# A change to a kernel

A Trainium2 kernel in Tile. Each change is traced through the code before it is run; then its result is given, and at the end why.

## The inputs

From the reference program:

~~~python
D_MODEL = 1024
BATCH = 1
SEQ = 512
DEPTH = 2
N_META = 16
CHUNK = 64
PAD = CHUNK - N_META
D_FF = 2816
EPS = 1e-6
N_MIXERS = 2
N_RET = (DEPTH + 1) // 2
N_GLA = DEPTH // 2
RET_HEADS = 4
RET_DK = D_MODEL // RET_HEADS
RET_DV = 2 * D_MODEL // RET_HEADS
RET_IN = 2 * D_MODEL + 4 * D_MODEL
ROPE_BASE = 10000.0
GLA_HEADS = 4
GLA_DK = D_MODEL // 2 // GLA_HEADS
GLA_DV = D_MODEL // GLA_HEADS
GLA_RANK = 16
GLA_TAU = 16.0
GLA_HK = GLA_HEADS * GLA_DK
GLA_HV = GLA_HEADS * GLA_DV
GLA_IN = 2 * GLA_HK + 2 * GLA_HV + GLA_RANK
kernel_name = "hybrid_retnet_gla_macaron_meta"
_drawn_inputs = setup_inputs
def setup_inputs(seed: int = 0) -> dict:
    key = jax.random.key(seed)
    ks = jax.random.split(key, 20)
    nrm = lambda k, shape, fan_in: jax.random.normal(k, shape, jnp.float32) * (fan_in ** -0.5)
    gain = lambda k, shape: 1.0 + 0.01 * jax.random.normal(k, shape, jnp.float32)
    return {
        "x": jax.random.normal(ks[0], (BATCH, SEQ, D_MODEL), jnp.float32),
        "meta_tokens": jax.random.normal(ks[1], (N_META, D_MODEL), jnp.float32),
        "norm_ffn1": gain(ks[2], (DEPTH, D_MODEL)),
        "ffn1_w_in": nrm(ks[3], (DEPTH, D_MODEL, 2 * D_FF), D_MODEL),
        "ffn1_w_out": nrm(ks[4], (DEPTH, D_FF, D_MODEL), D_FF),
        "norm_mix": gain(ks[5], (DEPTH, D_MODEL)),
        "norm_ffn2": gain(ks[6], (DEPTH, D_MODEL)),
        "ffn2_w_in": nrm(ks[7], (DEPTH, D_MODEL, 2 * D_FF), D_MODEL),
        "ffn2_w_out": nrm(ks[8], (DEPTH, D_FF, D_MODEL), D_FF),
        "ret_w_in": nrm(ks[9], (N_RET, D_MODEL, RET_IN), D_MODEL),
        "ret_head_norm": gain(ks[10], (N_RET, RET_HEADS, RET_DV)),
        "ret_w_out": nrm(ks[11], (N_RET, RET_HEADS * RET_DV, D_MODEL), RET_HEADS * RET_DV),
        "gla_w_in": nrm(ks[12], (N_GLA, D_MODEL, GLA_IN), D_MODEL),
        "gla_w_gate": nrm(ks[13], (N_GLA, GLA_RANK, GLA_HK), GLA_RANK),
        "gla_b_gate": 0.1 * jax.random.normal(ks[14], (N_GLA, GLA_HK), jnp.float32),
        "gla_head_norm": gain(ks[15], (N_GLA, GLA_HEADS, GLA_DV)),
        "gla_w_out": nrm(ks[16], (N_GLA, GLA_HV, D_MODEL), GLA_HV),
        "final_norm": gain(ks[17], (D_MODEL,)),
    }
def setup_inputs(seed=0):
    import zlib
    import numpy as np
    out = dict(_drawn_inputs(seed))
    spreads = {}
    factors = {'norm_ffn1': 6.463,
     'norm_mix': 3.266,
     'norm_ffn2': 26.076,
     'ret_head_norm': 31.301,
     'gla_b_gate': 3.061,
     'gla_head_norm': 64.0,
     'final_norm': 32.907}
    for name, (base, spread) in spreads.items():
        noise = np.random.default_rng([zlib.crc32(name.encode()), seed]).standard_normal(out[name].shape)
        drawn = base * np.exp(spread * noise) if base else spread * noise
        out[name] = __import__('jax').numpy.asarray(drawn.astype(out[name].dtype))
    for name, factor in factors.items():
        out[name] = (out[name] * factor).astype(out[name].dtype)
    return out
~~~

## The kernel

This version passes the check below. Parts that the changes do not touch are left out, as marked.

~~~python
import collections
from contextlib import ExitStack
import numpy as np
import concourse.bass as bass
import concourse.tile as tile
from concourse import mybir
from concourse._compat import with_exitstack
F32 = mybir.dt.float32
F32R = mybir.dt.float32r
I32 = mybir.dt.int32
AF = mybir.ActivationFunctionType
ALU = mybir.AluOpType
P = 128
D = 1024
KD = D // P
NM = 16
T = 528
EPS = 1e-6
NF = 22
GROUPS = ((0, 4), (4, 6), (6, 10), (10, 14), (14, 18), (18, 22))
HALVES = ((0, 264), (264, 528))
# ... lines 22 to 31 stand in the diff
AHEAD = 5
G_F1, G_MIX, G_F2, G_FIN, G_RH, G_GH, G_BG = 0, 16, 32, 48, 56, 72, 80
NG = 84
class Weights:
    UNIT = ("a11", "s2", "s1", "s3", "a12", "s4", "a22")
    FIRST = ("s2", "s1", "a11", "s3", "a12", "s4", "a22")
    def __init__(self, tc, ctx, raw_bufs=4, bufs=7):
        self.nc = tc.nc
        self.raw_pool = ctx.enter_context(tc.tile_pool(name="wraw", bufs=raw_bufs))
        self.pool = ctx.enter_context(tc.tile_pool(name="wsplit", bufs=bufs))
        self.raw_bufs, self.bufs = raw_bufs, bufs
        self.chunks, self.raw = [], {}
        self.plan, self.parts, self.sums = [], {}, {}
        self.loaded = self.done = self.split = self.taken = 0
        self.live = set()
        self.sum_pool = None
    def add(self, key, ap):
        n = ap.shape[1]
        c = len(self.chunks)
# ... lines 51 to 57 stand in the diff
            if q == "s3":
                between()
            self.plan.append((key + (q,), c, q, PW, {"s4": c, "a22": c + 1}.get(q)))
    def _load(self):
        while self.loaded < min(self.done + self.raw_bufs, len(self.chunks)):
            ap = self.chunks[self.loaded]
            t = self.raw_pool.tile([P, CW], F32, tag="raw", name=f"raw{self.loaded}")
# ... lines 65 to 68 left out
        V = self.nc.vector
# ... lines 70 to 75 left out
            a, b, op = {"s1": ("a21", "a22", V.tensor_add), "s2": ("s1", "a11", V.tensor_sub),
                        "s3": ("a11", "a21", V.tensor_sub), "s4": ("a12", "s2", V.tensor_sub)}[q]
# ... lines 78 to 90 left out
            hi = self.pool.tile([P, PW], F32R, tag="hi", name=f"whi{i}")
# ... lines 92 to 101 left out
        bufs = self.raw_bufs
# ... lines 103 to 105 left out
    def get(self, key):
        i = self.taken
        assert self.plan[i][0] == key, (self.plan[i][0], key)
        n = 1
        while len(key) == len(self.plan[i][0]) and i + n < len(self.plan) and self.plan[i + n][0] == key:
            n += 1
        self.taken += n
        self.live.update(range(i, i + n))
        self._split(i + n)
        return [(j,) + self.parts.pop(j) for j in range(i, i + n)]
    @staticmethod
    def at(w, c):
        _, hi, lo = w[c // PW]
        c %= PW
        return hi[:, c:c + P], lo[:, c:c + P]
    def fetch(self, ahead=AHEAD):
        self._split(self.taken + ahead)
    def free(self, w):
        self.live.difference_update(j for j, _, _ in w)
@with_exitstack
def trunk(ctx, tc, a):
    nc = tc.nc
    V, S, G = nc.vector, nc.scalar, nc.gpsimd
    const = ctx.enter_context(tc.tile_pool(name="const", bufs=1))
    resid = ctx.enter_context(tc.tile_pool(name="resid", bufs=1))
    upool = ctx.enter_context(tc.tile_pool(name="upool", bufs=1))
    tmp = ctx.enter_context(tc.tile_pool(name="tmp", bufs=2))
    acc = ctx.enter_context(tc.tile_pool(name="acc", bufs=2, space=bass.MemoryType.PSUM))
    W = Weights(tc, ctx)
    def plan_ffn(w_in, w_out, layer, which):
        def out(gi, ds):
            f0, f1 = GROUPS[gi]
            for d in ds:
                W.add((which, layer, "o", gi, d), w_out[layer, d, :, f0 * P:f1 * P])
        for gi, (f0, f1) in enumerate(GROUPS):
# ... lines 141 to 147 left out
            for f in range(f0, f1, 2):
                for s, o in (("g", 0), ("u", NF)):
                    mine, ds = ds[:per], ds[per:]
# ... lines 151 to 153 left out
                    out(gi - 1, mine[per // 2:])
        out(len(GROUPS) - 1, range(KD))
    def plan_ro(h):
        for dp in range(4):
            W.add(("ro", h, dp), a["ret_o"][h, dp])
    def plan_ret():
# ... lines 160 to 173 stand in the diff
        for p in range(2):
            for h in (2 * p, 2 * p + 1):
                W.add(("gq", h), a["gla_in"][h])
                if h == 0:
                    W.add(("gw",), a["gla_gate"])
                W.add(("gk", h), a["gla_in"][4 + h])
# ... lines 180 to 200 left out
    gains = const.tile([P, NG], F32, name="gains")
# ... lines 202 to 211 left out
    ones = const.tile([P, P], F32, name="ones")
# ... lines 213 to 215 left out
    uh = [upool.tile([P, T], F32R, tag=f"uh{d}", name=f"uh{d}") for d in range(KD)]
    ul = [upool.tile([P, T], F32R, tag=f"ul{d}", name=f"ul{d}") for d in range(KD)]
    rb = upool.tile([P, T], F32, tag="rb", name="rb")
    rc = upool.tile([P, 8], F32, tag="rc", name="rc")
    count = [0]
    pend = collections.deque()
    def later(n, fn):
        pend.append([n, fn])
    def hook():
        W.fetch()
        if pend:
            pend[0][0] -= 1
            if pend[0][0] <= 0:
                pend.popleft()[1]()
    def drain_pending():
        while pend:
            pend.popleft()[1]()
    def mm3(ps, lh, ll, rh, rl, start, stop, **kw):
        nc.tensor.matmul(ps, lhsT=lh, rhs=rh, start=start, stop=False, **kw)
        nc.tensor.matmul(ps, lhsT=lh, rhs=rl, start=False, stop=False, **kw)
        nc.tensor.matmul(ps, lhsT=ll, rhs=rh, start=False, stop=stop, **kw)
    other = {}
    def psum_pool(banks):
        count[0] += 1
        other["banks"], other["turn"] = banks, 0
        return tc.tile_pool(name=f"psum{count[0]}", bufs=1, space=bass.MemoryType.PSUM)
    def acc_tile(name):
        other["turn"] += 1
        if other["banks"] == 2 and other["turn"] % 3 == 0:
            return other["pool"].tile([P, 2, 512], F32, tag="acc", name=name)
        return acc.tile([P, 2, 512], F32, tag="acc", name=name)
    def bank(name):
        return other["pool"].tile([P, 512], F32, tag="bank", name=name, bufs=other["banks"])
    def proj(ps_out, w, off, nk, xh, xl, rng):
        for k in range(nk):
            mm3(ps_out, *W.at(w, off + k * P),
                xh[k][:, rng[0]:rng[1]], xl[k][:, rng[0]:rng[1]], k == 0, k == nk - 1)
# ... lines 253 to 278 stand in the diff
        t0 = min(b[0] for b in by)
        sq = tmp.tile([P, T], F32, tag="sqa", name=f"sqa_{name}", bufs=1)
        def scaled(d):
            g = gains[:, gcol + d:gcol + d + 1]
            split_scaled(uh[d][:, t0:], ul[d][:, t0:], x[d][:, t0:], g)
# ... lines 284 to 287 left out
                t = tmp.tile([P, T], F32, tag="sg", name=f"sq_{name}_{d}")
# ... lines 289 to 299 left out
        def stats():
            st = bank(f"st_{name}")
            col, first = 0, True
            cols = []
            for b0, w, nb, _ in by:
                for j in range(nb):
                    nc.tensor.matmul(st[:w, col + j:col + j + 1], lhsT=sq[:, b0 + j * w:b0 + (j + 1) * w],
                                     rhs=ones[:, 0:1], start=first, stop=b0 == by[-1][0] and j == nb - 1,
                                     skip_group_check=True)
# ... lines 309 to 317 stand in the diff
                n = m // nb
                V.tensor_tensor(dg[:w, b0:b0 + m].rearrange("p (j t) -> p j t", j=nb),
                                ident[:w, :n].unsqueeze(1).broadcast_to([w, nb, n]),
                                r.unsqueeze(2).broadcast_to([w, nb, n]), ALU.mult)
            def spread():
                for b0, w, nb, m in by:
                    bc = bank(f"bc_{name}_{b0}")
                    nc.tensor.matmul(bc[:, :m], lhsT=ones[:w, :], rhs=dg[:w, b0:b0 + m], start=True, stop=True)
                    S.copy(rb[:, b0:b0 + m], bc[:, :m])
            later(2, spread)
        feed.scaled, feed.squared, feed.gcol = scaled, squared, gcol
        return feed
    def split_scaled(hi, lo, src, by_row):
        S.activation(hi, src, AF.Copy, scale=by_row)
        V.scalar_tensor_tensor(lo, src, by_row, hi.bitcast(F32), ALU.mult, ALU.subtract)
    def pair(t, halves):
# ... lines 334 to 339 stand in the diff
        wd = a1 - a0
        with tc.tile_pool(name=f"h_{me}", bufs=10) as hp, tc.tile_pool(name=f"t_{me}", bufs=1) as tp, \
                tc.tile_pool(name=f"s_{me}", bufs=4) as sp, psum_pool(4) as pp:
            W.sum_pool = sp
            other["pool"] = pp
            th = [tp.tile([P, 4, 264], F32R, tag=f"th{k}", name=f"th{me}{k}") for k in range(4)]
            tl = [tp.tile([P, 4, 264], F32R, tag=f"tl{k}", name=f"tl{me}{k}") for k in range(4)]
            def hidden(f, hh, hl, up):
                hh.append(hp.tile([P, T], F32R, tag="hh", name=f"hh{me}{f}"))
                hl.append(hp.tile([P, T], F32R, tag="hl", name=f"hl{me}{f}"))
                split(hh[-1][:, a0:], hl[-1][:, a0:], up[:, a0:])
            def tiles(s, f):
                return tmp.tile([P, T], F32, tag={"g": "sg", "u": "hf"}[s], name=f"{s}{me}{f}")
            normed = [None] * KD
            def norm(k):
                normed[k] = hp.tile([P, T], F32, tag=("hh", "hl")[k // 4], name=f"un{me}{k}")
                V.scalar_tensor_tensor(normed[k][:, a0:], x[k][:, a0:], gains[:, gcol + k:gcol + k + 1], rb[:, a0:],
# ... lines 357 to 408 stand in the diff
                    V.tensor_mul(view(sg), o, view(rb))
                S.activation(sg[:, a0:], sg[:, a0:], AF.Silu)
                for o, view in outs["u"]:
                    V.tensor_mul(view(up), o, view(rb))
                V.tensor_mul(up[:, a0:], up[:, a0:], sg[:, a0:])
                hidden(f, hh, hl, up)
# ... lines 415 to 417 left out
            for gi, (f0, f1) in enumerate(GROUPS):
                hh, hl = [], []
                for f in range(f0, f1 if gi == 0 else f0):
                    ps, outs = {}, {}
                    for s in "gu":
# ... lines 423 to 436 left out
                        if (s, f) == (("g", 1) if late else ("u", 0)):
                            drain_pending()
# ... lines 439 to 449 left out
                for f in range(f0, f0 if gi == 0 else f1, 2):
                    sg, up = [], []
                    for s in "gu":
                        res = [tiles(s, f + i) for i in range(2)]
                        mine, todo = todo[:per], todo[per:]
                        def done(i, hf, a_, b_):
                            o = res[i][:, halves[hf][0]:halves[hf][1]]
                            if s == "g":
                                if a_ is None:
                                    S.activation(o, b_, AF.Silu)
                                else:
                                    V.tensor_add(o, a_, b_)
                                    S.activation(o, o, AF.Silu)
                            else:
                                g = sg[i][:, halves[hf][0]:halves[hf][1]]
                                if a_ is None:
                                    V.tensor_mul(o, b_, g)
# ... lines 467 to 473 stand in the diff
                            sg = res
                        else:
                            for i in range(2):
                                hidden(f + i, hh, hl, res[i])
                key = lambda d, gi=gi: (which, layer, "o", gi, d)
                if gi < len(GROUPS) - 1:
# ... lines 480 to 484 left out
    def out_steps(name, key, hh, hl, halves, scale, feed, per=1):
        nk, wd = len(hh), width(halves)
# ... lines 487 to 503 left out
        for st in out_steps(*args, **kw):
            st()
    def out_last(key, hh, hl, halves, scale):
        nk, wd = len(hh), width(halves)
        tail = 6
        sqa = [upool.tile([P, T], F32, tag=f"ul{hf}", name=f"sqf{hf}") for hf in range(2)]
        ws, ps, xg = {}, {}, {}
        out_a = a["out"].rearrange("(d p) t -> p d t", p=P)
        def evac(d, hf):
# ... lines 513 to 516 left out
            else:
                t = tmp.tile([P, T], F32, tag="hf", name=f"sqf{hf}_{d}")
                S.activation(t[:, :wd], x[d][:, r0:r1], AF.Square)
                if (d, hf) == (KD - 1, 1):
                    return t
                V.tensor_add(sqa[hf][:, :wd], sqa[hf][:, :wd], t[:, :wd])
        def gained(d):
# ... lines 524 to 530 stand in the diff
                for i in range(2):
                    d = 2 * q + i
                    V.scalar_tensor_tensor(y[:, i * wd:(i + 1) * wd], x[d][:, r0:r1], gains[:, G_FIN + d:G_FIN + d + 1], bc[:, :wd],
                                           ALU.mult, ALU.mult)
                nc.sync.dma_start(out_a[:, 2 * q:2 * q + 2, :], y.rearrange("p (b t) -> p b t", b=2))
        for d in range(KD):
# ... lines 537 to 542 left out
            for hf, (r0, r1) in enumerate(halves[:len(ps[d])]):
                proj(ps[d][hf], ws[d], 0, nk, hh, hl, (r0, r1))
                if hf == 1:
                    W.free(ws[d])
                hook()
            for hf in range(1 if d >= KD - tail else 2):
# ... lines 549 to 555 stand in the diff
            proj(ps[d][1], ws[d], 0, nk, hh, hl, (r0, r1))
            W.free(ws[d])
            hook()
            last = evac(d, 1)
            gained(d)
        drain_pending()
        drain_pending()
        yt = [acc_tile(f"yt{j}") for j in range(2)]
        def turn(d):
            for j in range(2):
                nc.tensor.transpose(yt[j][:, d // 4, (d % 4) * P:(d % 4 + 1) * P], xg[d][:, j * P:(j + 1) * P], ident)
        for d in range(KD - 2):
            turn(d)
        st = bank("st_fb")
        for i, sq in enumerate((sqa[1], last)):
            for j in range(2):
                nc.tensor.matmul(st[:, j:j + 1], lhsT=sq[:, j * P:(j + 1) * P], rhs=ones[:, 0:1],
# ... lines 573 to 581 stand in the diff
                ys = (tmp.tile([P, T], F32, tag="hf", name=f"yb{j}{b}") if j else
                      upool.tile([P, T], F32, tag=f"ul{6 + b}", name=f"yb{j}{b}"))[:, :512]
                if j == 0:
                    S.activation(ys, yt[j][:, b, :], AF.Copy, scale=r[:, j:j + 1])
                else:
# ... lines 587 to 602 stand in the diff
                        w = W.get(("rqk", (0 if s == "q" else 8) + 2 * h + m))
                        ps.append(acc_tile(f"p{s}{h}{m}"))
                        for hf, r in enumerate(HALVES):
                            proj(ps[m][:, hf, :264], w, 0, KD, uh, ul, r)
# ... lines 607 to 617 stand in the diff
                        V.tensor_mul(pair(pa, HALVES), ps[0][:, :, :264], pair(tab[:, ca, :], HALVES))
                        V.tensor_mul(pair(pb, HALVES), ps[1][:, :, :264], pair(tab[:, cb, :], HALVES))
# ... lines 620 to 654 stand in the diff
                        for m in range(2):
                            kh, kl = qk["k", m]
                            qh, ql = qk["q", m]
# ... lines 658 to 725 stand in the diff
            other["pool"] = pp
            masks = gp.tile([P, 7, P], I32, tag="masks", name="masks")
            nc.sync.dma_start(masks, a["lmask"])
            zh = gp.tile([P, T], F32R, tag="goh00", name="zh")
# ... lines 730 to 764 left out
            def qk_done(t, ps):
                kind, h = t[0], t[1] if len(t) > 1 else 0
                if kind == "gz":
                    drain_pending()
                    z = tmp.tile([P, T], F32, tag="hf", name="gz")
# ... lines 770 to 786 left out
            def levels(p, filler):
# ... lines 788 to 833 left out
                PF = [gp.tile([P, 2, 1280], F32R, tag=f"PF{i}", name=f"PF{i}{p}") for i in range(2)]
# ... lines 835 to 884 left out
                                    hold["ps"] = acc_tile(f"gv{p}{j}{m}")
# ... lines 886 to 895 left out
                def turn(jt):
                    t0, c = (0, 4) if jt == 0 else (NM + (jt - 1) * P, jt - 1)
                    tv = bank(f"tv{p}{jt}")
                    for j in range(2):
                        for m in range(2):
                            nc.tensor.transpose(tv[:, (2 * j + m) * P:(2 * j + m + 1) * P], vt[j, m][:, t0:t0 + P], ident)
                    split_scaled(pr["v"][0][:, jt, :], pr["v"][1][:, jt, :], tv, rc[:, c:c + 1])
# ... lines 903 to 924 left out
            def pv(p, j):
# ... lines 926 to 929 left out
                for m in range(2):
# ... lines 931 to 934 left out
                    for n, (jt, Pt, src, dst) in enumerate(todo):
                        mm3(po[:, m, dst], vh[:, jt, c], vl[:, jt, c], Pt[0][:, j, src], Pt[1][:, j, src],
                            n == 0, n == len(todo) - 1)
                ob = gp.tile([P, 2, 512], F32, tag="Pd", name=f"gob{h}")
                V.tensor_copy(ob, po)
                s2 = tmp.tile([P, T], F32, tag="sg", name=f"gs2{h}")
                s1 = tmp.tile([P, T], F32, tag="sqa", name=f"gs1{h}", bufs=1)
# ... lines 942 to 948 stand in the diff
                        V.scalar_tensor_tensor(t[:, :512], ob[:, m, :], gc, bc, ALU.mult, ALU.mult)
                        V.tensor_mul(t[:, :512], t[:, :512], pr["sg"][j, m])
                        if p == 0:
                            oh = gp.tile([P, T], F32R, tag=f"goh{j}{m}", name=f"goh{h}{m}")
                            ol = gp.tile([P, T], F32R, tag=f"gol{j}{m}", name=f"gol{h}{m}")
                        else:
                            if m == 0:
                                both = gp.tile([P, 4, T], F32R, tag=("A", "v0")[j], name=f"gohl{h}")
                            oh, ol = both[:, 2 * m, :], both[:, 2 * m + 1, :]
# ... lines 958 to 964 stand in the diff
            proj_tiles([("gz",), ("gq", 0)], qk_done)
            gates()
            proj_tiles([("gk", 0), ("gq", 1), ("gk", 1)], qk_done)
            def out_step(dp):
                og = pairs[0]["og"]
# ... lines 970 to 1036 left out
    rope = np.zeros((RH, 2, P, 2, T), f32)
# ... lines 1038 to 1061 left out
    ro = f["ret_w_out"][0].reshape(4, 4, P, 4, 2, P)
# ... lines 1063 to 1070 left out
    go = f["gla_w_out"][0].reshape(2, 4, P, 4, 2, P)
# ... lines 1072 to 1093 left out
~~~

## The check

Each version is built for the chip and then run in the instruction-level simulator with its race detector on. The run must end, and the outputs must be finite and agree with the reference within bounds. A version can fail by a data race, a semaphore race, a deadlock, NaN or inf, wrong values, a read of memory that it has not written, or a refusal by the build. The simulator fills memory that was never written with NaN and refuses most reads of bytes that still belong to an earlier tile. Tile gives a tile its slot at its first write; tiles of one tag take their slots in the order in which the code first writes them, while other ready work may be reordered; a deadlock over slots is found when the kernel is built.

## Change 1, to the kernel above

~~~diff
--- before.py
+++ after.py
@@ -22,10 +22,11 @@
 GHALVES = ((0, 272), (272, 528))
 XHALVES = ((16, 272), (272, 528))
 RH, RDV = 4, 512
-JT = 112
-JW = (112, 112, 112, 112, 80)
-CUT = 112
-BY_JT = ((0, 112, 4, 448), (448, 80, 1, 80))
+NJ = 5
+JW = (128, 128, 128, 128, 16)
+PO = (0, 528, 928, 1200, 1344, 1360)
+RB = 2
+BY_JT = ((0, 128, 4, 512), (512, 16, 1, 16))
 BY_P = ((16, 128, 4, 512), (0, 128, 1, 16))
 CW = 1024
 PW = 512
@@ -51,7 +52,7 @@
         self.chunks.append(ap)
         for o in range(0, n, PW):
             self.plan.append((key, c, o, min(PW, n - o), o + PW >= n))
-    def add_unit(self, key, ap1, ap2, order, between):
+    def add_unit(self, key, ap1, ap2, order, between=lambda: None):
         c = len(self.chunks)
         self.chunks += [ap1, ap2]
         for q in order:
@@ -160,14 +161,19 @@
         for h in range(RH):
             for j in (2 * h, 2 * h + 1):
                 W.add(("rqk", j), a["ret_in"][j])
-            if h in (1, 2):
-                plan_ro(h - 1)
             for j in (8 + 2 * h, 8 + 2 * h + 1):
                 W.add(("rqk", j), a["ret_in"][j])
+            if h:
+                plan_ro(h - 1)
             for s, o in (("rv", 16), ("rg", 32)):
-                for m in range(4):
-                    W.add((s, h, m), a["ret_in"][o + 4 * h + m])
-        plan_ro(RH - 2)
+                for m in range(0, 4, 2):
+                    c = o + 4 * h + m
+                    if h == 0 and s == "rv":
+                        W.add((s, h, m), a["ret_in"][c])
+                        W.add((s, h, m + 1), a["ret_in"][c + 1])
+                    else:
+                        W.add_unit((s, h, m), a["ret_in"][c], a["ret_in"][c + 1],
+                                   W.FIRST if h == 0 and m == 0 else W.UNIT)
         plan_ro(RH - 1)
     def plan_gla():
         W.add(("gz",), a["gla_in"][24])
@@ -253,26 +259,28 @@
     def split(hi, lo, src):
         S.copy(hi, src)
         V.tensor_sub(lo, src, hi.bitcast(F32))
-    def rsqrt_rows(sq, n, width, name, finish):
-        w = 88 if n == 264 else 128
+    def rsqrt_rows(sq, parts, width, name, finish):
+        n = sq.shape[1]
+        np_ = n // parts
+        w = 88 if n % 264 == 0 else 128
         nj = n // w
         st = bank(f"st_{name}")
         for j in range(nj):
             nc.tensor.matmul(st[:w, j:j + 1], lhsT=sq[:, j * w:(j + 1) * w], rhs=ones[:, 0:1],
                              start=(j == 0), stop=(j == nj - 1), skip_group_check=True)
-        ms = tmp.tile([P, 4], F32, tag="ms", name=f"ms_{name}")
+        ms = tmp.tile([P, 8], F32, tag="ms", name=f"ms_{name}")
         V.tensor_scalar(ms[:w, :nj], st[:w, :nj], 1.0 / width, EPS, ALU.mult, ALU.add)
-        r = tmp.tile([P, 4], F32, tag="r", name=f"r_{name}")
+        r = tmp.tile([P, 8], F32, tag="r", name=f"r_{name}")
         G.tensor_tensor(r[:w, :nj], ms[:w, :nj], half_neg[:w, :nj], ALU.pow)
-        dg = tmp.tile([P, 512], F32, tag="dg", name=f"dg_{name}", bufs=1)
+        dg = tmp.tile([P, T], F32, tag="hf", name=f"dg_{name}")
         V.tensor_tensor(dg[:w, :n].rearrange("p (j t) -> p j t", j=nj),
                         ident[:w, :w].unsqueeze(1).broadcast_to([w, nj, w]),
                         r[:w, :nj].unsqueeze(2).broadcast_to([w, nj, w]), ALU.mult)
-        def spread():
-            bc = bank(f"bc_{name}")
-            nc.tensor.matmul(bc[:, :n], lhsT=ones[:w, :], rhs=dg[:w, :n], start=True, stop=True)
-            finish(bc)
-        return spread
+        def spread(q):
+            bc = bank(f"bc_{name}{q}")
+            nc.tensor.matmul(bc[:, :np_], lhsT=ones[:w, :], rhs=dg[:w, q * np_:(q + 1) * np_], start=True, stop=True)
+            finish(bc, q)
+        return [lambda q=q: spread(q) for q in range(parts)]
     def enter(gcol, by, lag=1):
         count[0] += 1
         name = f"n{count[0]}"
@@ -309,9 +317,9 @@
                     first = False
                 cols.append(col)
                 col += nb
-            dg = tmp.tile([P, T], F32, tag="dg", name=f"dg_{name}", bufs=1)
+            dg = tmp.tile([P, T], F32, tag="hf", name=f"dg_{name}")
             for (b0, w, nb, m), c in zip(by, cols):
-                ms = tmp.tile([P, 4], F32, tag="ms", name=f"ms_{name}{c}")
+                ms = tmp.tile([P, 8], F32, tag="ms", name=f"ms_{name}{c}")
                 V.tensor_scalar(ms[:w, :nb], st[:w, c:c + nb], 1.0 / D, EPS, ALU.mult, ALU.add)
                 r = rc[:w, c:c + nb]
                 G.tensor_tensor(r, ms[:w, :nb], half_neg[:w, :nb], ALU.pow)
@@ -334,6 +342,55 @@
         return t[:, halves[0][0]:halves[1][1]].rearrange("p (b t) -> p b t", b=2)
     def width(halves):
         return halves[0][1] - halves[0][0]
+    def t_sums(pool, name, th, tl, halves, k, u1, u2):
+        (a0, a1), (b0, b1) = halves
+        wd = a1 - a0
+        t = pool.tile([P, 4, 264], F32, tag="su", name=f"tt{name}{k}")
+        V.tensor_sub(t[:, 0, :wd], u1[:, b0:b1], u1[:, a0:a1])
+        V.tensor_sub(t[:, 1, :wd], u2[:, b0:b1], t[:, 0, :wd])
+        V.tensor_sub(t[:, 2, :wd], u2[:, b0:b1], u1[:, b0:b1])
+        V.tensor_sub(t[:, 3, :wd], u2[:, a0:a1], t[:, 1, :wd])
+        split(th[k][:, :, :wd], tl[k][:, :, :wd], t[:, :, :wd])
+    def unit(key, name, first, halves, th, tl, pool, mid, done):
+        wd = width(halves)
+        ps = {b: bank(f"{b}{name}")[:, :wd] for b in "XYZ"[:min(3, other["banks"])]}
+        if "Z" not in ps:
+            ps["Z"] = acc_tile(f"Z{name}")[:, 0, :wd]
+        su = pool.tile([P, 4, 264], F32, tag="su", name=f"su{name}")
+        s1, s5, u2, u3 = (su[:, i, :wd] for i in range(4))
+        started = set()
+        def quarter(q, into, what):
+            w = W.get(key + (q,))
+            for k in range(4):
+                if what[0] == "t":
+                    i = int(what[1]) - 1
+                    rh, rl = th[k][:, i, :wd], tl[k][:, i, :wd]
+                else:
+                    kk = k + 4 * (int(what[1]) - 1)
+                    r0, r1 = halves[int(what[2]) - 1]
+                    rh, rl = uh[kk][:, r0:r1], ul[kk][:, r0:r1]
+                mm3(ps[into], *W.at(w, k * P), rh, rl, k == 0 and into not in started, k == 3, skip_group_check=True)
+            started.add(into)
+            W.free(w)
+            hook()
+        for q in (W.FIRST if first else W.UNIT)[:3]:
+            quarter(q, *{"a11": ("X", "b11"), "s2": ("Y", "t2"), "s1": ("Z", "t1")}[q])
+            if q == "a11":
+                S.copy(s1, ps["X"])
+            elif q == "s1":
+                S.copy(s5, ps["Z"])
+            if q == ("a11" if first else "s2"):
+                V.tensor_add(u2, ps["Y"], s1)
+        mid()
+        quarter("s3", "Y", "t3")
+        V.tensor_add(u3, ps["Y"], s1)
+        quarter("a12", "X", "b21")
+        done(0, 0, None, ps["X"])
+        quarter("s4", "Z", "b22")
+        done(0, 1, ps["Z"], u2)
+        done(1, 1, u3, s5)
+        quarter("a22", "Y", "t4")
+        done(1, 0, ps["Y"], s1)
     def ffn(which, layer, halves, gcol, feed, late=False):
         me = f"{which}{layer}"
         (a0, a1), (b0, b1) = halves
@@ -357,52 +414,9 @@
                                        ALU.mult, ALU.mult)
                 return normed[k]
             def sums(k):
-                u1, u2 = norm(k), norm(k + 4)
-                t = tp.tile([P, 4, 264], F32, tag="tt", name=f"tt{me}{k}")
-                V.tensor_sub(t[:, 0, :wd], u1[:, b0:b1], u1[:, a0:a1])
-                V.tensor_sub(t[:, 1, :wd], u2[:, b0:b1], t[:, 0, :wd])
-                V.tensor_sub(t[:, 2, :wd], u2[:, b0:b1], u1[:, b0:b1])
-                V.tensor_sub(t[:, 3, :wd], u2[:, a0:a1], t[:, 1, :wd])
-                split(th[k][:, :, :wd], tl[k][:, :, :wd], t[:, :, :wd])
+                t_sums(tp, me, th, tl, halves, k, norm(k), norm(k + 4))
             def renorm(k, r0, r1):
                 split(uh[k][:, r0:r1], ul[k][:, r0:r1], normed[k][:, r0:r1])
-            def unit(s, f, first, mid, done):
-                ps = {b: bank(f"{b}{me}{s}{f}")[:, :wd] for b in "XYZ"}
-                su = tp.tile([P, 4, 264], F32, tag="su", name=f"su{me}{s}{f}")
-                s1, s5, u2, u3 = (su[:, i, :wd] for i in range(4))
-                started = set()
-                def quarter(q, into, what):
-                    w = W.get((which, layer, s, f, q))
-                    for k in range(4):
-                        if what[0] == "t":
-                            i = int(what[1]) - 1
-                            rh, rl = th[k][:, i, :wd], tl[k][:, i, :wd]
-                        else:
-                            kk = k + 4 * (int(what[1]) - 1)
-                            r0, r1 = halves[int(what[2]) - 1]
-                            rh, rl = uh[kk][:, r0:r1], ul[kk][:, r0:r1]
-                        mm3(ps[into], *W.at(w, k * P), rh, rl, k == 0 and into not in started, k == 3, skip_group_check=True)
-                    started.add(into)
-                    W.free(w)
-                    hook()
-                for q in (W.FIRST if first else W.UNIT)[:3]:
-                    quarter(q, *{"a11": ("X", "b11"), "s2": ("Y", "t2"), "s1": ("Z", "t1")}[q])
-                    if q == "a11":
-                        S.copy(s1, ps["X"])
-                    elif q == "s1":
-                        S.copy(s5, ps["Z"])
-                    if q == (W.FIRST if first else W.UNIT)[1 + first]:
-                        V.tensor_add(u2, ps["Y"], s1)
-                mid()
-                quarter("s3", "Y", "t3")
-                V.tensor_add(u3, ps["Y"], s1)
-                quarter("a12", "X", "b21")
-                done(0, 0, None, ps["X"])
-                quarter("s4", "Z", "b22")
-                done(0, 1, ps["Z"], u2)
-                done(1, 1, u3, s5)
-                quarter("a22", "Y", "t4")
-                done(1, 0, ps["Y"], s1)
             def evac(f, outs):
                 sg, up = tiles("g", f), tiles("u", f)
                 for o, view in outs["g"]:
@@ -467,7 +481,8 @@
                                 else:
                                     V.tensor_add(o, a_, b_)
                                     V.tensor_mul(o, o, g)
-                        unit(s, f, gi == 1 and f == f0 and s == "g", lambda: [st() for st in mine[:per // 2]], done)
+                        unit((which, layer, s, f), f"{me}{s}{f}", gi == 1 and f == f0 and s == "g", halves, th, tl, tp,
+                             lambda: [st() for st in mine[:per // 2]], done)
                         for st in mine[per // 2:]:
                             st()
                         if s == "g":
@@ -524,7 +539,7 @@
             r0, r1 = halves[1]
             xg[d] = upool.tile([P, wd], F32, tag=f"uh{d}", name=f"xg{d}")
             S.activation(xg[d], x[d][:, r0:r1], AF.Copy, scale=gains[:, G_FIN + d:G_FIN + d + 1])
-        def first_half(bc):
+        def first_half(bc, _):
             r0, r1 = halves[0]
             for q in range(4):
                 y = upool.tile([P, T], F32, tag=f"ul{2 + q}", name=f"y{q}")[:, :2 * wd]
@@ -549,7 +564,7 @@
                 evac(d, hf)
                 if hf == 1:
                     gained(d)
-        later(1, lambda: later(1, rsqrt_rows(sqa[0], wd, D, "fa", first_half)))
+        later(1, lambda: later(1, rsqrt_rows(sqa[0][:, :wd], 1, D, "fa", first_half)[0]))
         for d in range(KD - tail, KD):
             ps[d].append((bank(f"pl2_{d}") if d % 2 else acc_tile(f"pl2_{d}")[:, 0, :])[:, :wd])
             r0, r1 = halves[1]
@@ -573,9 +588,9 @@
                                  start=(i + j == 0), stop=(i == 1), skip_group_check=True)
         for d in range(KD - 2, KD):
             turn(d)
-        ms = tmp.tile([P, 4], F32, tag="ms", name="ms_fb")
+        ms = tmp.tile([P, 8], F32, tag="ms", name="ms_fb")
         V.tensor_scalar(ms[:, :2], st[:, :2], 1.0 / D, EPS, ALU.mult, ALU.add)
-        r = tmp.tile([P, 4], F32, tag="r", name="r_fb")
+        r = tmp.tile([P, 8], F32, tag="r", name="r_fb")
         G.tensor_tensor(r[:, :2], ms[:, :2], half_neg[:, :2], ALU.pow)
         for b in range(2):
             for j in range(2):
@@ -587,16 +602,33 @@
                     V.tensor_scalar(ys, yt[j][:, b, :], r[:, j:j + 1], None, ALU.mult)
                 nc.sync.dma_start(a["out_b"][j * P:(j + 1) * P, b * 512:(b + 1) * 512], ys)
     def retention(feed):
-        with tc.tile_pool(name="retp", bufs=1) as rp, psum_pool(2) as pp:
+        with tc.tile_pool(name="retp", bufs=1) as rp, tc.tile_pool(name="rets", bufs=3) as sp, psum_pool(RB) as pp:
             other["pool"] = pp
-            og = {}
+            W.sum_pool = sp
+            (a0, a1), (b0, b1) = HALVES
+            wd = a1 - a0
+            th = [rp.tile([P, 4, 264], F32R, tag=f"th{k}", name=f"rth{k}") for k in range(4)]
+            tl = [rp.tile([P, 4, 264], F32R, tag=f"tl{k}", name=f"rtl{k}") for k in range(4)]
+            og, normed, tabs = {}, [None] * KD, {}
+            def tables(h, queue):
+                for i, s in enumerate("qk"):
+                    tabs[s] = rp.tile([P, 2, T], F32, tag="ph" if s == "q" else "pl", name=f"rope{s}{h}")
+                    queue.dma_start(tabs[s], a["rope"][h, i])
+            def norm(k):
+                if k % 4 == 0:
+                    normed[k] = rp.tile([P, 4, T], F32, tag="v" + "hl"[k // 4], name=f"run{k}")
+                u = normed[k - k % 4][:, k % 4, :]
+                V.scalar_tensor_tensor(u, x[k], gains[:, G_MIX + k:G_MIX + k + 1], rb, ALU.mult, ALU.mult)
+                return u
+            def sums(k):
+                t_sums(rp, "r", th, tl, HALVES, k, norm(k), norm(k + 4))
+            def renorm(r0, r1):
+                for k in range(KD):
+                    split(uh[k][:, r0:r1], ul[k][:, r0:r1], normed[k - k % 4][:, k % 4, r0:r1])
             def out(h, fd=None):
                 out_proj(f"r{h}", lambda dp: ("ro", h, dp), og[h][0], og[h][1], HALVES, 1.0, fd, per=2)
-            for h in range(RH):
-                tabs, qk = {}, {}
-                for i, s in enumerate("qk"):
-                    tabs[s] = rp.tile([P, 2, T], F32, tag="rope" + s, name=f"rope{s}{h}")
-                    nc.sync.dma_start(tabs[s], a["rope"][h, i])
+            def head(h):
+                qk = {}
                 def rope(s):
                     ps = []
                     for m in range(2):
@@ -607,11 +639,12 @@
                             if hf == 1:
                                 W.free(w)
                             hook()
-                    if h == 0 and s == "q":
-                        drain_pending()
                     tab = tabs[s]
-                    for c in range(2):
-                        V.tensor_mul(tab[:, c, :], tab[:, c, :], rb)
+                    if h == 0:
+                        if s == "q":
+                            drain_pending()
+                        for c in range(2):
+                            V.tensor_mul(tab[:, c, :], tab[:, c, :], rb)
                     for m, (ca, cb, op) in enumerate(((0, 1, ALU.subtract), (1, 0, ALU.add))):
                         pa = tmp.tile([P, T], F32, tag="sg", name=f"ra{s}{h}{m}")
                         pb = tmp.tile([P, T], F32, tag="hf", name=f"rb{s}{h}{m}")
@@ -620,35 +653,49 @@
                         V.tensor_tensor(pa, pa, pb, op)
                         qk[s, m] = [rp.tile([P, T], F32R, tag=f"{s}{i}{m}", name=f"{s}{i}{m}_{h}") for i in range(2)]
                         split(qk[s, m][0], qk[s, m][1], pa)
-                rope("q")
-                if h in (1, 2):
-                    out(h - 1)
-                rope("k")
-                vt = []
-                for m in range(4):
-                    w = W.get(("rv", h, m))
-                    pv = acc_tile(f"pv{h}{m}")
-                    for hf, r in enumerate(HALVES):
-                        proj(pv[:, hf, :264], w, 0, KD, uh, ul, r)
-                        if hf == 1:
-                            W.free(w)
-                        hook()
-                    vt.append(rp.tile([P, T], F32, tag=f"gs{m}", name=f"vt{h}{m}"))
-                    S.copy(pair(vt[m], HALVES), pv[:, :, :264])
-                vh = rp.tile([P, 5, RDV], F32R, tag="vh", name=f"vh{h}")
-                vl = rp.tile([P, 5, RDV], F32R, tag="vl", name=f"vl{h}")
+                vt, sgs, v, sc_parts = [], [], [], []
+                def values():
+                    if h == 0:
+                        for m in range(4):
+                            w = W.get(("rv", h, m))
+                            pv = acc_tile(f"pv{h}{m}")
+                            vt.append(rp.tile([P, T], F32, tag=f"gs{m}", name=f"vt{h}{m}"))
+                            for hf, r in enumerate(HALVES):
+                                proj(pv[:, hf, :264], w, 0, KD, uh, ul, r)
+                                if hf == 1:
+                                    W.free(w)
+                                hook()
+                                if m == 3:
+                                    renorm(*r)
+                            S.copy(pair(vt[m], HALVES), pv[:, :, :264])
+                            if m < 2:
+                                sums(m + 2)
+                        return
+                    for m0 in (0, 2):
+                        vt.extend(rp.tile([P, T], F32, tag=f"gs{m0 + i}", name=f"vt{h}{m0 + i}") for i in range(2))
+                        def done(i, hf, p_, q_, m0=m0):
+                            o = vt[m0 + i][:, HALVES[hf][0]:HALVES[hf][1]]
+                            if p_ is None:
+                                S.copy(o, q_)
+                            else:
+                                V.tensor_add(o, p_, q_)
+                        unit(("rv", h, m0), f"rv{h}{m0}", False, HALVES, th, tl, rp, lambda: None, done)
                 def turn(j):
-                    j0, jw = j * JT, JW[j]
+                    if not v:
+                        v.extend(rp.tile([P, NJ, RDV], F32R, tag="v" + i, name=f"v{i}{h}") for i in "hl")
+                    j0, jw = j * P, JW[j]
                     tv = bank(f"tv{h}{j}")
                     for m in range(4):
                         nc.tensor.transpose(tv[:jw, m * P:(m + 1) * P], vt[m][:, j0:j0 + jw], ident)
-                    split_scaled(vh[:jw, j, :], vl[:jw, j, :], tv[:jw, :], rc[:jw, j:j + 1])
-                ph, pl, sgs = [], [], []
+                    if h == 0:
+                        split_scaled(v[0][:jw, j, :], v[1][:jw, j, :], tv[:jw, :], rc[:jw, j:j + 1])
+                    else:
+                        split(v[0][:jw, j, :], v[1][:jw, j, :], tv[:jw, :])
                 def score(j):
-                    j0, jw = j * JT, JW[j]
+                    if not sc_parts:
+                        sc_parts.extend(rp.tile([P, PO[-1]], F32R, tag="p" + i, name=f"p{i}{h}") for i in "hl")
+                    j0, jw = j * P, JW[j]
                     sc = acc_tile(f"sc{h}{j}")
-                    ph.append(rp.tile([P, T - j0], F32R, tag=f"ph{j}", name=f"ph{h}{j}"))
-                    pl.append(rp.tile([P, T - j0], F32R, tag=f"pl{j}", name=f"pl{h}{j}"))
                     segs = HALVES if j == 0 else ((j0, T),)
                     n = segs[0][1] - segs[0][0]
                     for b, (i0, i1) in enumerate(segs):
@@ -658,68 +705,101 @@
                             mm3(sc[:jw, b, :n], kh[:, j0:j0 + jw], kl[:, j0:j0 + jw], qh[:, i0:i1], ql[:, i0:i1],
                                 m == 0, m == 1)
                     V.tensor_mul(sc[:jw, 0, :jw], sc[:jw, 0, :jw], causal[:jw, :jw])
-                    src = sc[:jw, :len(segs), :n]
-                    dst = [t[j][:jw, :].rearrange("p (b t) -> p b t", b=len(segs)) for t in (ph, pl)]
-                    split(dst[0], dst[1], src)
-                def gate(m):
-                    w = W.get(("rg", h, m))
-                    pg = acc_tile(f"pg{h}{m}")
-                    sg = rp.tile([P, T], F32, tag=f"gs{m}", name=f"gs{h}{m}")
-                    for hf, r in enumerate(HALVES):
-                        proj(pg[:, hf, :264], w, 0, KD, uh, ul, r)
-                        if hf == 1:
-                            W.free(w)
+                    dst = [t[:jw, PO[j]:PO[j + 1]].rearrange("p (b t) -> p b t", b=len(segs)) for t in sc_parts]
+                    split(dst[0], dst[1], sc[:jw, :len(segs), :n])
+                def steps():
+                    for j in range(NJ):
+                        score(j)
+                        turn(j)
+                def gates(m0, mid, use):
+                    mine = [rp.tile([P, T], F32, tag=f"gs{m0 + i}", name=f"gs{h}{m0 + i}") for i in range(2)]
+                    def done(i, hf, p_, q_):
+                        r0, r1 = HALVES[hf]
+                        o = mine[i][:, r0:r1]
+                        if p_ is None:
+                            S.activation(o, q_, AF.Silu)
+                        else:
+                            V.tensor_add(o, p_, q_)
+                            S.activation(o, o, AF.Silu)
+                        use(m0 + i, r0, r1, o)
+                    unit(("rg", h, m0), f"rg{h}{m0}", h == 0 and m0 == 0, HALVES, th, tl, rp, mid, done)
+                    sgs.extend(mine)
+                def pv(into):
+                    sqs = tmp.tile([P, T], F32, tag="sqa", name=f"osq{h}", bufs=1)
+                    for m in range(4):
+                        po = acc_tile(f"po{h}{m}")
+                        for j in range(NJ):
+                            j0, jw = j * P, JW[j]
+                            for hf, (r0, r1) in enumerate(((0, P), (P, T))):
+                                i0 = max(r0, j0)
+                                if i0 >= r1:
+                                    continue
+                                c = slice(PO[j] + i0 - j0, PO[j] + r1 - j0)
+                                mm3(po[:, hf, i0 - r0:r1 - r0], v[0][:jw, j, m * P:(m + 1) * P],
+                                    v[1][:jw, j, m * P:(m + 1) * P], sc_parts[0][:jw, c], sc_parts[1][:jw, c],
+                                    j == 0, j == (NJ - 1 if hf else 0))
                         hook()
-                    V.tensor_mul(pair(sg, HALVES), pg[:, :, :264], pair(rb, HALVES))
-                    S.activation(sg, sg, AF.Silu)
-                    sgs.append(sg)
-                for j in range(5):
-                    score(j)
-                    turn(j)
-                for m in range(4):
-                    gate(m)
-                sqs = tmp.tile([P, T], F32, tag="sqa", name=f"osq{h}", bufs=1)
-                for m in range(4):
-                    po = acc_tile(f"po{h}{m}")
-                    for j in range(5):
-                        j0, jw = j * JT, JW[j]
-                        for hf, (r0, r1) in enumerate(((0, CUT), (CUT, T))):
-                            i0 = max(r0, j0)
-                            if i0 >= r1:
-                                continue
-                            lastj = max(jj for jj in range(5) if jj * JT < r1)
-                            mm3(po[:, hf, i0 - r0:r1 - r0],
-                                vh[:jw, j, m * P:(m + 1) * P], vl[:jw, j, m * P:(m + 1) * P],
-                                ph[j][:jw, i0 - j0:r1 - j0], pl[j][:jw, i0 - j0:r1 - j0],
-                                j == 0, j == lastj)
-                    hook()
-                    t = sqs if m == 0 else tmp.tile([P, T], F32, tag="sg", name=f"osq{h}{m}")
-                    gc = gains[:, G_RH + 4 * h + m:G_RH + 4 * h + m + 1]
-                    for hf, (r0, r1) in enumerate(((0, CUT), (CUT, T))):
-                        S.activation(t[:, r0:r1], po[:, hf, :r1 - r0], AF.Square)
-                        V.scalar_tensor_tensor(sgs[m][:, r0:r1], po[:, hf, :r1 - r0], gc, sgs[m][:, r0:r1],
+                        t = sqs if m == 0 else tmp.tile([P, T], F32, tag="sg", name=f"osq{h}{m}")
+                        for hf, r in enumerate(((0, P), (P, T))):
+                            o = po[:, hf, :r[1] - r[0]]
+                            S.activation(t[:, r[0]:r[1]], o, AF.Square)
+                            into(m, o, r)
+                        if m:
+                            V.tensor_add(sqs, sqs, t)
+                    return sqs
+                def stats(sqs, fin):
+                    for sp_ in rsqrt_rows(sqs, 2, RDV, f"ro{h}", lambda bc, q: fin(bc, *HALVES[q])):
+                        later(1, sp_)
+                def gain(m):
+                    return gains[:, G_RH + 4 * h + m:G_RH + 4 * h + m + 1]
+                def result():
+                    og[h] = [rp.tile([P, 4, T], F32R, tag="v" + i, name=f"og{i}{h}") for i in "hl"]
+                    og[h] = [[t[:, m, :] for m in range(4)] for t in og[h]]
+                rope("q")
+                if h == 0:
+                    sums(0)
+                rope("k")
+                if h:
+                    out(h - 1)
+                else:
+                    sums(1)
+                values()
+                if h < RH - 1:
+                    if h:
+                        steps()
+                    gates(0, (lambda: None) if h else steps, lambda *_: None)
+                    gates(2, lambda: None, lambda *_: None)
+                    def into(m, o, r):
+                        V.scalar_tensor_tensor(sgs[m][:, r[0]:r[1]], o, gain(m), sgs[m][:, r[0]:r[1]],
                                                ALU.mult, ALU.mult)
-                    if m:
-                        V.tensor_add(sqs, sqs, t)
-                tags = [[f"og{i}{m}" for m in range(4)] for i in range(2)]
-                if h == RH - 1:
-                    tags = [[f"{s}{i}{m}" for s in "qk" for m in range(2)] for i in range(2)]
-                og[h] = [[rp.tile([P, T], F32R, tag=tags[i][m], name=f"og{i}{h}{m}") for m in range(4)]
-                         for i in range(2)]
-                def finish(q0, q1, h=h, sgs=sgs):
-                    def fin(bc):
+                    sqs = pv(into)
+                    result()
+                    def fin(bc, q0, q1):
                         for m in range(4):
                             t = tmp.tile([P, T], F32, tag="hf", name=f"og{h}{m}{q0}")[:, :q1 - q0]
                             V.tensor_mul(t, sgs[m][:, q0:q1], bc[:, :q1 - q0])
                             split(og[h][0][m][:, q0:q1], og[h][1][m][:, q0:q1], t)
-                    return fin
-                def stats(sqs=sqs, h=h, finish=finish):
-                    for q, (q0, q1) in enumerate(HALVES):
-                        later(1, rsqrt_rows(sqs[:, q0:q1], q1 - q0, RDV, f"ro{h}{q}", finish(q0, q1)))
-                later(1, stats)
-                if h == RH - 1:
-                    out(h - 1)
-                    drain_pending()
+                    later(1, lambda: stats(sqs, fin))
+                    tables(h + 1, nc.scalar)
+                else:
+                    steps()
+                    ob = [rp.tile([P, T], F32, tag=f"q{m // 2}{m % 2}", name=f"ob{m}") for m in range(4)]
+                    def into(m, o, r):
+                        V.tensor_scalar(ob[m][:, r[0]:r[1]], o, gain(m), None, ALU.mult)
+                    sqs = pv(into)
+                    result()
+                    def fin(bc, q0, q1):
+                        for m in range(4):
+                            V.tensor_mul(ob[m][:, q0:q1], ob[m][:, q0:q1], bc[:, :q1 - q0])
+                    def use(m, r0, r1, sg):
+                        V.tensor_mul(sg, sg, ob[m][:, r0:r1])
+                        split(og[h][0][m][:, r0:r1], og[h][1][m][:, r0:r1], sg)
+                    later(1, lambda: stats(sqs, fin))
+                    gates(0, lambda: None, use)
+                    gates(2, lambda: None, use)
+            tables(0, nc.sync)
+            for h in range(RH):
+                head(h)
             out(RH - 1, feed)
     def gla(feed):
         with tc.tile_pool(name="glap", bufs=1) as gp, psum_pool(2) as pp:
@@ -942,7 +1022,7 @@
                 S.activation(s1[:, :512], ob[:, 0, :], AF.Square)
                 S.activation(s2[:, :512], ob[:, 1, :], AF.Square)
                 V.tensor_add(s1[:, :512], s1[:, :512], s2[:, :512])
-                def fin(bc):
+                def fin(bc, _):
                     for m in range(2):
                         gc = gains[:, G_GH + 2 * h + m:G_GH + 2 * h + m + 1]
                         t = tmp.tile([P, 528], F32, tag="hf", name=f"gt{h}{m}")
@@ -958,7 +1038,7 @@
                         split(oh[:, NM:], ol[:, NM:], t[:, :512])
                         pr["og"][j, m] = (oh, ol)
                 pr.setdefault("og", {})
-                return lambda: rsqrt_rows(s1, 512, 256, f"go{h}", fin)
+                return lambda: rsqrt_rows(s1[:, :512], 1, 256, f"go{h}", fin)[0]
             def run(steps):
                 for st in steps:
                     st()
~~~

### Trace

1. The diff in order.
- Constants: `NJ`, `JW`, `PO`, `RB = 2`, `BY_JT` now in blocks of 128.
- `add_unit`: default for `between`.
- `plan_ret`: `plan_ro(h - 1)` moved after the k tiles; rv and rg become seven-quarter units, except rv of head 0.
- `rsqrt_rows`: takes `parts`, returns a list of spreads; `dg` moves to tag "hf", `ms` and `r` widen to 8. `enter`: the same tag and width change.
- `t_sums` and `unit`: lifted out of `ffn`; `unit` takes X, Y (and Z if there are three) from `bank`, otherwise Z from `acc_tile`.
- `ffn` and the final norm: calls adapted.
- `retention`: rewritten. Tags vh/vl hold normed rows, v and og; ph/pl hold rope tables and scores; gs0..gs3 hold vt and the gates; the pool "rets" is added. PSUM comes from `psum_pool(RB)`.
- `gla`: `fin(bc, _)` and the new call.

2. Block arithmetic. Scores of block j span 528 − 128j columns: 528, 400, 272, 144, 16. The running sums are 528, 928, 1200, 1344, 1360, which is `PO`. In `pv`, j=0 with hf=0 uses columns 0..128 and stops at j=0. With hf=1 and j=0, the slice is 128..528; j=2 gives i0=256 and slice 928..1200; j=4 gives 1344..1360 and the stop. The output slice `i0 - r0:r1 - r0` is at most 400 wide, inside one bank. The indices hold.

3. Norm statistics. `BY_JT` fills `rc` columns 0..3 on 128 rows and column 4 on 16 rows. `turn` reads `rc[:jw, j:j + 1]` with `JW` 128 and 16, so each row read was written. The first statistics matmul writes 128 rows with start set, and the 16-row one does not set start. By the Trainium skill's PSUM page, the clear covers the quadrants written, so column 4 finds its bits clear and overwrites.

4. `rsqrt_rows` on `sqs`: n=528, 528 % 264 = 0, w=88, nj=6, two parts of 264, or three blocks each. For 512, w=128 and nj=4. For 264, w=88 and nj=3. `ms` holds 8 columns. `half_neg` is now read to column 6; its declaration is left out and no finding can rest on it.

5. `dg` in tag "hf" (two buffers): can it be trapped between its write and its spreads? After heads 0..2, `later(1, lambda: stats(sqs, fin))` is popped by the first of the four hooks in the next `rope("q")`; the two spreads go at the second and third. `pb`, the next rope use of "hf", is written after all four. Inside `fin` q=0, each `t` can reuse the other slot as it is released while `dg` stays. In `enter`, rope drains before `pb` for head 0, and `gz` follows `drain_pending()`. This closes.

6. Plan against use. Head 0: q two, k two, four rv, rg m=0 in FIRST order, rg m=2 in UNIT order. The code gets `rope("q")`, `rope("k")`, four `W.get(("rv", h, m))`, then `gates(0, ...)` with `first` equal to `h == 0 and m0 == 0`. Later heads place `out(h - 1)` after `rope("k")`, matching `if h: plan_ro(h - 1)`. The last `out(RH - 1, feed)` matches `plan_ro(RH - 1)`. The keys line up.

7. Renormalisation. `sums(0)` reads `rb`, written in the spread that runs inside `rope("q")`. Sums run for k = 0, 1, then 2 and 3 after rv m = 0, 1. `renorm(*r)` at m=3 follows the projection of the same half, so the old rows are read first. All eight `normed` slices exist by then. vh and vl are first written as `v` later, after renorm's reads, and the slot release orders that.

8. PSUM capacity in retention. `acc` has two buffers of two banks, 4. `bank` has `bufs=other["banks"]`, 2. The extra "acc" tile in `other["pool"]` is 2. The sum is 8, exactly PSUM. The "bank" tag therefore has two slots, not more.

9. `unit` with two banks: `"XYZ"[:min(3, other["banks"])]` is "XY", so X and Y are the two "bank" tiles and Z is `acc_tile(...)[:, 0, :wd]`. In head 0's `gates(0, steps, ...)`, FIRST begins s2 → Y, s1 → Z, a11 → X. All three are written before `mid()`. After it, `quarter("s3", "Y", "t3")` and `quarter("a12", "X", "b21")` go on accumulating into the same tiles. X and Y thus keep both slots through `mid()`.

10. What does `mid` ask for? For head 0 it is `steps`, running `score(j)` and `turn(j)` for j = 0..4. `score` takes an `acc_tile`; `turn(0)` does `tv = bank(f"tv{h}{j}")`, a third tile of tag "bank". Its first write is the transpose of `vt[0]`, after X and Y in code order, so X and Y own the slots and tv00 waits for one to be released. Could the later quarters run ahead and release one?

11. Release of X: its last reader is `done(0, 0, None, ps["X"])`, which does `S.activation(o, q_, AF.Silu)` into `mine[0]`, tag gs0, in "retp" with `bufs=1`. That slot belongs to `vt[0]`, also tag gs0, written in `values`. `vt[0]` is released only after its last readers, the transposes `nc.tensor.transpose(tv[:jw, ...], vt[m][:, j0:j0 + jw], ident)` in `turn(0)` to `turn(4)`. Those need tv00, hence a bank slot.

12. Release of Y: u2 and u3 read it early, but it is refilled by a22 and last read by `done(1, 0, ps["Y"], s1)`, which writes `mine[1]`, tag gs1. `done(1, 1, u3, s5)` first writes gs1 even earlier. gs1 is held by `vt[1]`, read by the same `turn` transposes. The circle closes on this side as well: tv00 → X or Y released → gs0 or gs1 free → vt read by `turn` → tv00. Reordering the remaining ready quarters does not break it, because the blocked edge is the gate write, not PE order.

13. Other heads: for h = 1, 2 `steps()` runs before `gates(0, ...)` with an empty mid, and for h = 3 likewise, so each tv is read and released before X and Y are written. In `ffn`, `psum_pool(4)` leaves a fourth bank beside X, Y and Z, and its gate tiles are in `tmp`. Only head 0 is affected.

14. Weighing. The arithmetic, keys, norms and `dg` move close. The head 0 cycle involves two slots, both held, and both release paths pass through single-buffered tags whose old tiles need the third bank. It does not depend on timing, so it holds on every schedule. Slot deadlocks are found when the kernel is built, before any value is computed. The forecast is a deadlock.

Verdict before the run: it deadlocks (chance of passing: 4 in 100).

### Result

The version deadlocked.

~~~text
DeadlockException: Deadlock detected!
Tile tv00_5620 (needed by I-5621, InstMatmult from kernel.py::689) is waiting for a slot of tag 'bank' of pool 'psum5' (bufs=2); all of that tag's slots are held by Xrg00_5539, Yrg00_5540.
Tile sc02_5644 (needed by I-5645, InstMatmult from kernel.py::240) is waiting for a slot of tag 'acc' of pool 'psum5' (bufs=1); all of that tag's slots are held by Zrg00_5541.
Tile ropeq1_6013 (needed by I-6014, InstDMACopy from kernel.py::616) is waiting for a slot of tag 'ph' of pool 'retp' (bufs=1); all of that tag's slots are held by ph0_5600.
Tile ropek1_6015 (needed by I-6016, InstDMACopy from kernel.py::616) is waiting for a slot of tag 'pl' of pool 'retp' (bufs=1); all of that tag's slots are held by pl0_5601.
Tile gs00_5537 (needed by I-5732, InstActivation from kernel.py::720) is waiting for a slot of tag 'gs0' of pool 'retp' (bufs=1); all of that tag's slots are held by vt00_5242.
Tile gs01_5538 (needed by I-5753, InstTensorTensor from kernel.py::722) is waiting for a slot of tag 'gs1' of pool 'retp' (bufs=1); all of that tag's slots are held by vt01_5312.
Tile whi220_5831 (needed by I-5833, InstTensorCopy from kernel.py::94) is waiting for a slot of tag 'hi' of pool 'wsplit' (bufs=7); all of that tag's slots are held by whi213_5594, whi214_5711, whi215_5728, whi216_5747, whi217_5767, whi218_5793, whi219_5812.
Tile raw108_5852 (needed by I-5853, InstDMACopy from kernel.py::66) is waiting for a slot of tag 'raw' of pool 'wraw' (bufs=4); all of that tag's slots are held by raw104_5561, raw105_5579, raw106_5797, raw107_5816.
If the tiles on a line above must be live at the same time, raise bufs= for their tag or give some of them another tag.
  line 1169, in kernel: with tile.TileContext(nc) as tc:
~~~

## Trying a fix

Steps 10 to 12 found it: tv00 needs a 'bank' slot, both held by Xrg00 and Yrg00, whose gate writes wait on vt00 and vt01. sc02 likewise waits on Zrg00. Head 0 must finish `steps` before its first gate unit, as heads 1 and 2 already do.

~~~diff
--- before.py
+++ after.py
@@ -766,7 +766,6 @@
                 values()
                 if h < RH - 1:
-                    if h:
-                        steps()
-                    gates(0, (lambda: None) if h else steps, lambda *_: None)
+                    steps()
+                    gates(0, lambda: None, lambda *_: None)
                     gates(2, lambda: None, lambda *_: None)
                     def into(m, o, r):
~~~

The tv and score tiles are written and read before X, Y and Z, so vt leaves gs0 and gs1 without needing a gate tile. `steps` takes no weights and calls no hook, so the plan still matches and no tile is added. The remaining risk is a hidden fault: in head 3, `bc` waits for X, but the a12 quarter and its Silu release X without `bc`. A pass is likely. Chance of passing: 80 in 100.

The patched version passed the check.

The pass confirms that the cycle is gone and that the version's remaining paths, head 3's `bc` included, build and agree in the simulator; the patched version was not run on a chip. The patch cures the fault. It gives up `steps` inside head 0's first gate unit. `RB = 4`, with a fourth bank as in `ffn`, is another place to mend.

## Why change 1 failed

The rule is the slot rule of the check: a tile takes its slot at its first write, and a slot is free only after its old tile's last use. Before the change retention had no `unit`: the loop over `score(j)` and `turn(j)` ended before `gate(m)` took its PSUM tile, so no slot that `score` or `turn` still needed was held by a tile that waited for `vt` to be freed.

On a chip. The build stops while the instructions are being ordered, so no program exists and nothing reaches a chip.

On a chip. The build stops while the instructions are being ordered, so no program exists and nothing reaches a chip.

The trace in hindsight. The forecast of a deadlock was right, and steps 9 to 12 decided it. Step 9 placed Z in an `acc_tile` but did not follow it to the wait of sc02, which hangs on the same cycle. The build stopped before any value was computed, so the values, the renormalised rows among them, and the lifetime of `dg` from `rsqrt_rows` were first tested by the patched version, which passed.

To carry over. When a callback runs while a unit holds accumulators, count the slots of each tag the callback needs against those held, and follow each accumulator's last reader to the slot that it must write. A shortage alone is only a wait; it is a deadlock when that slot is freed only by work of the callback that itself waits for the accumulator.
